# A change to a kernel

A Trainium2 kernel in Tile for eight cores. Each change is traced through the code before it is run; then its result is given, and at the end why.

## The inputs

From the reference program:

~~~python
D_MODEL = 2048
BATCH = 1
SEQ = 256
DEPTH = 2
MLA_HEADS = 8
MLA_Q_LORA = 512
MLA_KV_LORA = 512
MLA_NOPE = 128
MLA_ROPE = 64
MLA_V = 128
MLA_QK = MLA_NOPE + MLA_ROPE
MLSTM_HEADS = 4
MLSTM_DK = 128
MLSTM_DV = 256
MLSTM_CHUNK = 128
CONV_WIDTH = 4
FORGET_BIAS = 3.0
DIL_HEADS = 16
DIL_HEAD_DIM = 128
DIL_PATTERNS = ((128, 1), (512, 4), (2048, 16))
DIL_BLOCK = 128
Q_BLOCK = 128
D_FF = 4 * D_MODEL
ROPE_THETA = 10000.0
NORM_EPS = 1e-6
N_EVEN = (DEPTH + 1) // 2
N_ODD = DEPTH // 2
EVEN_SPLIT_SIZES = (MLA_Q_LORA, MLA_KV_LORA, MLA_ROPE, 2 * MLSTM_HEADS * MLSTM_DK,
                    MLSTM_HEADS * MLSTM_DV, MLSTM_HEADS, MLSTM_HEADS, MLSTM_HEADS * MLSTM_DV)
EVEN_IN = sum(EVEN_SPLIT_SIZES)
EVEN_MIX = MLA_HEADS * MLA_V + MLSTM_HEADS * MLSTM_DV
ODD_MIX = DIL_HEADS * DIL_HEAD_DIM
kernel_name = 'hybrid_mla_mlstm_dilated_trunk'
_drawn_inputs = setup_float32
def setup_float32(seed: int = 0) -> dict:
    key = jax.random.key(0)
    ks = jax.random.split(key, 18)
    f32 = jnp.float32
    res = (2 * DEPTH) ** -0.5
    def dense(k, shape, fan_in, gain=1.0):
        return jax.random.normal(k, shape, f32) * (gain * fan_in ** -0.5)
    def norm_gain(k, shape):
        return 1.0 + 0.05 * jax.random.normal(k, shape, f32)
    return {
        'x': jax.random.normal(ks[0], (BATCH, SEQ, D_MODEL), f32),
        'norm_mix': norm_gain(ks[1], (DEPTH, D_MODEL)),
        'norm_mlp': norm_gain(ks[2], (DEPTH, D_MODEL)),
        'ev_w_in': dense(ks[3], (N_EVEN, D_MODEL, EVEN_IN), D_MODEL),
        'mla_q_norm': norm_gain(ks[4], (N_EVEN, MLA_Q_LORA)),
        'mla_w_uq': dense(ks[5], (N_EVEN, MLA_Q_LORA, MLA_HEADS * MLA_QK), MLA_Q_LORA),
        'mla_kv_norm': norm_gain(ks[6], (N_EVEN, MLA_KV_LORA)),
        'mla_w_ukv': dense(ks[7], (N_EVEN, MLA_KV_LORA, MLA_HEADS * (MLA_NOPE + MLA_V)), MLA_KV_LORA),
        'mlstm_conv_w': dense(ks[8], (N_EVEN, CONV_WIDTH, 2 * MLSTM_HEADS * MLSTM_DK), CONV_WIDTH),
        'mlstm_conv_b': 0.01 * jax.random.normal(ks[9], (N_EVEN, 2 * MLSTM_HEADS * MLSTM_DK), f32),
        'mlstm_b_i': 0.1 * jax.random.normal(ks[10], (N_EVEN, MLSTM_HEADS), f32),
        'mlstm_b_f': FORGET_BIAS + 0.1 * jax.random.normal(ks[11], (N_EVEN, MLSTM_HEADS), f32),
        'ev_w_out': dense(ks[12], (N_EVEN, EVEN_MIX, D_MODEL), EVEN_MIX, res),
        'od_w_qkv': dense(ks[13], (N_ODD, D_MODEL, 3 * ODD_MIX), D_MODEL),
        'od_w_out': dense(ks[14], (N_ODD, ODD_MIX, D_MODEL), ODD_MIX, res),
        'mlp_w1': dense(ks[15], (DEPTH, D_MODEL, D_FF), D_MODEL),
        'mlp_w2': dense(ks[16], (DEPTH, D_FF, D_MODEL), D_FF, res),
        'norm_final': norm_gain(ks[17], (D_MODEL,)),
    }
def setup_float32(seed=0):
    import zlib
    import numpy as np
    out = dict(_drawn_inputs(seed))
    spreads = {}
    factors = {'norm_mix': 4.209,
     'mla_q_norm': 8.0,
     'mla_kv_norm': 8.0,
     'mlstm_conv_b': 200.0,
     'mlstm_b_i': 24.712,
     'mlstm_b_f': 64.0}
    for name, (base, spread) in spreads.items():
        noise = np.random.default_rng([zlib.crc32(name.encode()), seed]).standard_normal(out[name].shape)
        drawn = base * np.exp(spread * noise) if base else spread * noise
        out[name] = __import__('jax').numpy.asarray(drawn.astype(out[name].dtype))
    for name, factor in factors.items():
        out[name] = (out[name] * factor).astype(out[name].dtype)
    return out
def setup_inputs():
    return {k: jnp.asarray(v).astype(jnp.bfloat16) for k, v in setup_float32(0).items()}
~~~

## The kernel

This version passes the check below.

~~~python
import numpy as np
import concourse.bass as bass
from concourse import mybir
BF = mybir.dt.bfloat16
F32 = mybir.dt.float32
F32R = mybir.dt.float32r
AF = mybir.ActivationFunctionType
OP = mybir.AluOpType
AX = mybir.AxisListType
GROUPS = [list(range(8))]
EPS = 1e-6
NEG = -1e30
def input_shard_spec():
    ax = ("core_a", "core_b", "hbm")
    return {
        "mla_w_uq": (None, None, ax),
        "mla_w_ukv": (None, None, ax),
        "ev_w_out": (None, None, ax),
        "od_w_out": (None, None, ax),
        "mlp_w1": (None, None, ax),
        "mlp_w2": (None, ax, None),
    }
def _tables():
    pos = np.arange(256, dtype=np.float32)
    def cs(d):
        half = d // 2
        inv = 10000.0 ** (-np.arange(half, dtype=np.float32) * 2.0 / d)
        ang = pos[:, None] * inv[None, :].astype(np.float32)
        return np.cos(ang), np.sin(ang)
    c32, s32 = cs(64)
    c64, s64 = cs(128)
    cols = []
    for c, s in ((c32, s32), (c64, s64)):
        for h in range(2):
            r = slice(h * 128, h * 128 + 128)
            cols += [c[r], s[r]]
    i = np.arange(128)[:, None]
    j = np.arange(128)[None, :]
    d = i - j
    cnt_diag = (d >= 0) * 1.0 + ((d >= 0) & (d % 4 == 0)) + ((d >= 0) & (d % 16 == 0))
    d2 = d + 128
    cnt_off = (d2 <= 128) * 1.0 + (d2 % 4 == 0) + (d2 % 16 == 0)
    sc = float(np.sqrt(128.0))
    def lg(c):
        return np.where(c > 0, np.log(np.maximum(c, 1e-9)) * sc, NEG)
    cols += [lg(cnt_off), lg(cnt_diag)]
    return np.ascontiguousarray(np.concatenate(cols, axis=1).astype(np.float32))
class Weights:
    def __init__(self, srcs):
        self.srcs, self.chunks, self.ids, self.arrival, self.uses = srcs, [], [], None, 2
    def tile(self, k, o, n=128):
        return self.chunks[k // 8][:, (k % 8) * 256 + o:(k % 8) * 256 + o + n]
class Plan:
    def __init__(self, slots):
        self.now, self.cost, self.dma = 11.0, 0.0, 10.0
        self.slots, self.count, self.free = slots, 0, set()
        self.procs, self.events, self.loads, self.emit_load = [], {}, [], None
    def spawn(self, gen, prio):
        self.procs.append([gen, self.now, prio, None])
    def fire(self, name):
        self.events[name] = self.now + self.cost
    def release(self, ids):
        self.free.update(ids)
    def used(self, w):
        w.uses -= 1
        if w.uses == 0:
            self.release(w.ids)
    def pump(self):
        while self.loads:
            w = self.loads[0]
            n = len(w.srcs)
            if any(i >= 0 and i not in self.free for i in range(self.count - self.slots, self.count - self.slots + n)):
                return
            w.ids = list(range(self.count, self.count + n))
            self.count += n
            self.emit_load(w)
            self.dma = max(self.dma, self.now) + 1.6 * n
            w.arrival = self.dma + 2.0
            self.loads.pop(0)
    def _ready(self, p):
        need = p[3]
        if need is None:
            return p[1]
        if isinstance(need, Weights):
            return None if need.arrival is None else max(p[1], need.arrival)
        if all(e in self.events for e in need):
            return max([p[1]] + [self.events[e] for e in need])
        return None
    def run(self):
        self.pump()
        while self.procs:
            cand = [(r, p) for p in self.procs for r in [self._ready(p)] if r is not None]
            assert cand, "no process can run"
            if min(r for r, _ in cand) > self.now:
                self.now = min(r for r, _ in cand)
            p = min((q for q in cand if q[0] <= self.now), key=lambda q: (q[1][2], q[0]))[1]
            self.cost = 0.0
            try:
                lat, prio, need = next(p[0])
                self.now += self.cost
                p[1], p[3] = self.now + lat, need
                p[2] = p[2] if prio is None else prio
            except StopIteration:
                self.now += self.cost
                self.procs.remove(p)
            self.pump()
def kernel(tc, ins, outs):
    nc = tc.nc
    SYNC = mybir.DependencyInfo(mybir.DependencyClass.Sync, mybir.DependencyReason.DATA)
    pid = nc.sync.partition_id()
    hd = pid // 2
    out = outs[0]
    tab = nc.inline_tensor(_tables())
    from contextlib import ExitStack
    with ExitStack() as es:
        cst = es.enter_context(tc.sbuf_pool(name="cst", bufs=1))
        wp = es.enter_context(tc.sbuf_pool(name="wp", bufs=1))
        act = es.enter_context(tc.sbuf_pool(name="act", bufs=2))
        pp = es.enter_context(tc.psum_pool(name="pp", bufs=4))
        plan = Plan(24)
        recent = []
        def wdma(o, i, cost=1.5):
            ins_ = nc.sync.dma_start(out=o, in_=i)
            acc_ = 0.0
            for prev, c_ in reversed(recent):
                if acc_ >= 2.4:
                    tc.add_manual_dep(ins_.ins, prev.ins.name, SYNC, reason="pace weight loads")
                    break
                acc_ += c_
            recent.append((ins_, cost))
            return ins_
        def chunk():
            return wp.tile([128, 2048], BF, name="wch", tag="wch", bufs=plan.slots)
        x = ins["x"][0]
        win = ins["ev_w_in"][0]
        pa_ = nc.scalar.partition_id()
        pg_ = nc.gpsimd.partition_id()
        pv_ = nc.vector.partition_id()
        c256 = bass.ds(pid * 256, 256)
        c256a = bass.ds(pa_ * 256, 256)
        c256g = bass.ds(pg_ * 256, 256)
        def wcols(off, n):
            return win[:, bass.ds(off, n)].rearrange("(k p) n -> p k n", p=128)
        def k16(t):
            return t[:].rearrange("p (k n) -> p k n", k=16)
        def rows(ap):
            return ap.rearrange("o (k p) -> (o k) p", p=128)
        xn = [chunk() for h in range(2)]
        wA_ = [chunk() for _ in range(5)]
        wA = [k16(t) for t in wA_]
        G0 = cst.tile([24, 128], BF, name="G0")
        G = cst.tile([18, 128], BF, name="G")
        wkg = cst.tile([128, 16, 72], BF, name="wkg")
        T = cst.tile([128, 640], F32, name="T")
        wuq = cst.tile([128, 4, 192], BF, name="wuq")
        wukv = cst.tile([128, 4, 256], BF, name="wukv")
        xs = cst.tile([128, 2, 256], BF, name="xs")
        bif = cst.tile([128, 8], BF, name="bif")
        nc.scalar.dma_start(out=G0[0:16, :], in_=rows(ins["norm_mix"][0:1, :]))
        nc.scalar.dma_start(out=G0[16:20, :], in_=rows(ins["mla_q_norm"][0:1, :]))
        nc.scalar.dma_start(out=G0[20:24, :], in_=rows(ins["mla_kv_norm"][0:1, :]))
        wdma(xn[0][:], x[0:128, :])
        wact = cst.tile([128, 1], F32, name="wact")
        wz = cst.tile([128, 512], BF, name="wz")
        nc.vector.memset(wz[:], 0.0)
        nc.scalar.activation(wact[:], wz[:, 0:1], AF.Exp)
        wdma(wA[0], wcols(pid * 128, 128), 2.9)
        wdma(xn[1][:], x[128:256, :])
        wdma(wkg[:, :, 0:64], win[:, 1024:1088].rearrange("(k p) n -> p k n", p=128), 1.4)
        wdma(wkg[:, :, 64:72], win[:, 3136:3144].rearrange("(k p) n -> p k n", p=128), 0.9)
        nc.scalar.dma_start(out=G[8:12, :], in_=ins["mlstm_conv_w"][0, :, bass.ds(pa_ // 2 * 128, 128)])
        nc.scalar.dma_start(out=G[12:16, :], in_=ins["mlstm_conv_w"][0, :, bass.ds(pa_ // 2 * 128 + 512, 128)])
        nc.scalar.dma_start(out=G[16:17, :], in_=ins["mlstm_conv_b"][0:1, bass.ds(pa_ // 2 * 128, 128)])
        nc.scalar.dma_start(out=G[17:18, :], in_=ins["mlstm_conv_b"][0:1, bass.ds(pa_ // 2 * 128 + 512, 128)])
        wdma(wuq[:], ins["mla_w_uq"][0].rearrange("(k p) n -> p k n", p=128), 1.1)
        wdma(wukv[:], ins["mla_w_ukv"][0].rearrange("(k p) n -> p k n", p=128), 0.8)
        wdma(T[:, 0:128], tab[:, 0:128], 0.2)
        wdma(wA[1], wcols(hd * 128 + 1088, 128), 2.9)
        wdma(wA[2], wcols(hd * 128 + 1600, 128), 2.9)
        wdma(wA[4], wcols(pid * 128 + 2112, 128), 2.9)
        wdma(wA[3], wcols(pid * 128 + 3144, 128), 2.9)
        wdma(xs[:], x[:, c256].rearrange("(h t) n -> t h n", t=128), 0.4)
        wdma(T[:, 128:640], tab[:, 128:640], 0.8)
        hT = [k16(chunk()) for h in range(2)]
        plan.count = 9
        plan.dma = 35.0
        def emit_load(w):
            for src in w.srcs:
                t = chunk()
                for j in range(2):
                    wdma(t[:, j * 1024:(j + 1) * 1024].rearrange("p (k n) -> p k n", k=4),
                         src[j * 512:(j + 1) * 512, :].rearrange("(k p) n -> p k n", p=128), 0.8)
                w.chunks.append(t)
        plan.emit_load = emit_load
        def load_cols(src):
            w = Weights([src[i * 1024:(i + 1) * 1024, :] for i in range(src.shape[0] // 1024)])
            plan.loads.append(w)
            return w
        wo0 = load_cols(ins["ev_w_out"][0])
        w1 = [load_cols(ins["mlp_w1"][0][:, j * 256:(j + 1) * 256]) for j in range(4)]
        w2 = [load_cols(ins["mlp_w2"][0][:, j * 256:(j + 1) * 256]) for j in range(8)]
        wq = [load_cols(ins["od_w_qkv"][0][:, bass.ds(pid * 256 + t * 2048, 256)]) for t in range(3)]
        wo1 = load_cols(ins["od_w_out"][0])
        w1b = [load_cols(ins["mlp_w1"][1][:, j * 256:(j + 1) * 256]) for j in range(4)]
        w2b = [load_cols(ins["mlp_w2"][1][:, j * 256:(j + 1) * 256]) for j in range(8)]
        idf = cst.tile([128, 128], F32, name="idf")
        nc.gpsimd.memset(idf[:], 0.0)
        nc.gpsimd.affine_select(out=idf[:], in_=idf[:], compare_op=OP.not_equal, fill=1.0, base=0,
                                pattern=[[-1, 128]], channel_multiplier=1)
        nc.gpsimd.dma_start(out=G[0:2, :], in_=rows(ins["norm_mlp"][0:1, c256g]))
        nc.gpsimd.dma_start(out=G[2:4, :], in_=rows(ins["norm_mix"][1:2, c256g]))
        nc.gpsimd.dma_start(out=G[4:6, :], in_=rows(ins["norm_mlp"][1:2, c256g]))
        nc.gpsimd.dma_start(out=G[6:8, :], in_=ins["norm_final"][c256g].rearrange("(k p) -> k p", p=128))
        nc.gpsimd.dma_start(out=bif[:, 0:4], in_=ins["mlstm_b_i"][0:1, :].to_broadcast([128, 4]))
        nc.gpsimd.dma_start(out=bif[:, 4:8], in_=ins["mlstm_b_f"][0:1, :].to_broadcast([128, 4]))
        idb = cst.tile([128, 128], BF, name="idb")
        nc.vector.tensor_copy(idb[:], idf[:])
        mhalf = cst.tile([128, 2], F32, name="mhalf")
        nc.vector.memset(mhalf[:], -0.5)
        onesf = cst.tile([128, 1], F32, name="onesf")
        nc.vector.memset(onesf[:], 1.0)
        onesb = cst.tile([128, 1], BF, name="onesb")
        nc.vector.memset(onesb[:], 1.0)
        nones = cst.tile([128, 128], F32, name="nones")
        nc.gpsimd.memset(nones[:], -1.0)
        ntriu = cst.tile([128, 128], F32, name="ntriu")
        nc.gpsimd.affine_select(out=ntriu[:], in_=nones[:], compare_op=OP.is_ge, fill=0.0, base=0,
                                pattern=[[1, 128]], channel_multiplier=-1)
        masks = cst.tile([128, 384], BF, name="masks")
        nc.gpsimd.memset(masks[:, 0:128], 0.0)
        nc.gpsimd.affine_select(out=masks[:, 0:128], in_=masks[:, 0:128], compare_op=OP.is_ge, fill=NEG, base=0,
                                pattern=[[-1, 128]], channel_multiplier=1)
        mcaus, moff, mdiag = masks[:, 0:128], masks[:, 128:256], masks[:, 256:384]
        def mla_tab(h):
            return T[:, h * 64:h * 64 + 32], T[:, h * 64 + 32:h * 64 + 64]
        def dil_tab(h):
            return T[:, 128 + h * 128:192 + h * 128], T[:, 192 + h * 128:256 + h * 128]
        def mm(o, lhsT, rhs, start, stop):
            plan.cost += rhs.shape[-1] * 0.52e-3 + {BF: 0.0, F32R: 0.06}.get(rhs.dtype, rhs.shape[-1] * 0.52e-3 + 0.1)
            return nc.tensor.matmul(o, lhsT=lhsT, rhs=rhs, start=start, stop=stop)
        def transpose(o, i, ident):
            plan.cost += i.shape[0] * 0.6e-3
            return nc.tensor.transpose(o, i, ident)
        def acc(name):
            return pp.tile([128, 512], F32, name=name, tag="acc")
        def tps(name):
            return pp.tile([128, 512], F32, name=name, tag="tps")
        def tpsb(name):
            return pp.tile([128, 1024], BF, name=name, tag="tps")
        def col(name, n=1, dt=F32, bufs=4):
            return act.tile([128, n], dt, name=name, tag=name, bufs=bufs)
        wps = tps("warm")
        for i in range(7):
            mm(wps[:], lhsT=wz[:, 0:128], rhs=wz[:], start=True, stop=True)
        g = cst.tile([128, 42], F32, name="g")
        gps = tpsb("gps")
        nc.tensor.transpose(gps[:, 0:24], G0[:], idb[0:24, 0:24])
        nc.vector.tensor_copy(g[:, 0:24], gps[:, 0:24])
        gq = cst.tile([128, 1], F32, name="gq")
        def late_gains():
            gps = tpsb("gps")
            nc.tensor.transpose(gps[:, 0:18], G[:], idb[0:18, 0:18])
            nc.vector.tensor_copy(g[:, 24:42], gps[:, 0:18])
        biff = cst.tile([128, 2], F32, name="biff")
        def late_bias():
            nc.vector.tensor_copy(biff[:], bif[:].rearrange("p (a h) -> p a h", a=2)[:, :, bass.ds(pv_ // 2, 1)].rearrange("p a o -> p (a o)"))
        def rsqrt_mean(dst, ssq, n):
            nc.vector.tensor_scalar(out=dst, in0=ssq, scalar1=1.0 / n, scalar2=EPS, op0=OP.mult, op1=OP.add)
            nc.gpsimd.tensor_tensor(out=dst, in0=dst, in1=mhalf[:, 0:dst.shape[1]], op=OP.pow)
        def bcast_row(c, name):
            ps = tps("bcps")
            mm(ps[:, 0:128], lhsT=c.to_broadcast([128, 128]), rhs=idf[:], start=True, stop=True)
            r = act.tile([128, 128], F32, name=name, tag=name)
            nc.scalar.copy(r[:], ps[:, 0:128])
            return r
        def bc(ap, shape):
            return ap.unsqueeze(1).to_broadcast(shape)
        def exchange(h, dst, src, gather=True):
            if dst.dtype == BF:
                dst, src = dst.bitcast(F32), src.bitcast(F32)
            with tc.collective(replica_groups=GROUPS, shared_outs=[dst], sems=1, stream=f"h{h}") as cc:
                (s,) = cc.sems
                if gather:
                    cc.remote_dma_broadcast_einops(dst, src, remote_sem=s, repeat="R p f -> S p R f")
                else:
                    cc.remote_dma_broadcast_einops(dst, src, remote_sem=s, rearrange="R p S f -> S p R f")
                cc.wait_inc(s, 16, acquire=[dst])
        def ev_tile(h, n):
            return act.tile([128, 8, n], BF, name=f"ev{h}", tag=f"ev{h}", bufs=2)
        def mine_tile(h, n):
            return act.tile([128, n], BF, name=f"mine{h}", tag=f"mine{h}", bufs=2)
        def stat_into(mine, n, sqs):
            ps = tps("stps")
            for i, sq in enumerate(sqs):
                mm(ps[:, 0:1], lhsT=sq, rhs=onesb[:], start=i == 0, stop=i == len(sqs) - 1)
            nc.vector.tensor_copy(mine[:, n:n + 2].bitcast(F32), ps[:, 0:1])
        def stats_of(ev, n):
            return ev[:, :, n:n + 2].bitcast(F32).rearrange("p r o -> p (r o)")
        r2_, krr, rs0, rsb0, evc, kr_nat, lo_ = {}, {}, {}, {}, {}, {}, {}
        qkraw = cst.tile([128, 2, 3 + 256], F32R, name="qkraw")
        nc.vector.memset(qkraw[:, :, 0:3].bitcast(F32), 0.0)
        dcw = cst.tile([128, 8, 128], F32R, name="dcw")
        wuqr = cst.tile([128, 4, 192], F32R, name="wuqr")
        wukvr = cst.tile([128, 4, 256], F32R, name="wukvr")
        lfs = cst.tile([128, 2], F32, name="lfs")
        lft = cst.tile([128, 2, 2], F32, name="lft")
        gts = cst.tile([128, 2, 2], F32, name="gts")
        kTm = cst.tile([128, 256], BF, name="kTm")
        vm = cst.tile([128, 2, 128], BF, name="vm")
        og, qTm, rhsA = {}, {}, {}
        qkT_, qkrT_ = {}, {}
        va = cst.tile([128, 2, 128], BF, name="va")
        kTd = cst.tile([128, 2, 256], BF, name="kTd")
        vd = cst.tile([128, 2, 256], BF, name="vd")
        minem, xres = {}, {}
        xps, trs = {}, {}
        def idle_pe(n):
            for i in range(n):
                mm(wps[:], lhsT=wz[:, 0:128], rhs=wz[:], start=True, stop=True)
        def do_tr(h, i):
            ps = tpsb("xtp")
            for k in range(8):
                transpose(ps[:, k * 128:(k + 1) * 128], xn[h][:, (8 * i + k) * 128:(8 * i + k + 1) * 128], idb[:])
            xps[h, i] = ps
        def do_hi(h, i):
            tr = act.tile([128, 8, 128], F32, name="tr", tag="tr")
            s_ = slice(8 * i, 8 * i + 8)
            nc.vector.tensor_tensor(out=tr[:], in0=xps[h, i][:].rearrange("p (k t) -> p k t", k=8),
                                    in1=g[:, s_].unsqueeze(2).to_broadcast([128, 8, 128]), op=OP.mult)
            nc.scalar.copy(hT[h][:, s_, :], tr[:])
            trs[h, i] = tr
        def do_lo(h, i, eng):
            if i == 0:
                lo_[h] = act.tile([128, 16, 128], BF, name="lo", tag=f"mp{h}", bufs=1)
            s_ = slice(8 * i, 8 * i + 8)
            eng.tensor_tensor(out=lo_[h][:, s_, :], in0=trs[h, i][:], in1=hT[h][:, s_, :], op=OP.subtract)
        cps = {}
        def do_c(h, i):
            if i == 0:
                cps[h] = acc("ps1")
            src = (hT[h], lo_[h])[i]
            for k in range(16):
                mm(cps[h][:, 0:128], lhsT=wA[0][:, k], rhs=src[:, k], start=i == 0 and k == 0, stop=i == 1 and k == 15)
        def do_cpost(h):
            ps1 = cps[h]
            mine = act.tile([128, 130], F32R, name=f"minec{h}", tag=f"minec{h}", bufs=1)
            sq = act.tile([128, 128], F32, name="sqc", tag="dg")
            nc.scalar.activation(sq[:], ps1[:, 0:128], AF.Square)
            nc.vector.tensor_scalar(out=mine[:, 0:128], in0=ps1[:, 0:128], scalar1=gq[:], scalar2=None, op0=OP.mult)
            sps = tps("stps")
            mm(sps[:, 0:1], lhsT=sq[:], rhs=onesf[:], start=True, stop=True)
            nc.vector.tensor_copy(mine[:, 128:130], sps[:, 0:1].to_broadcast([128, 2]))
            ev = act.tile([128, 8, 130], F32R, name=f"evc{h}", tag=f"ev{h}", bufs=2)
            exchange(h, ev[:], mine[:])
            evc[h] = ev
            plan.fire(f"c{h}")
        xssq = {}
        def do_sq(h):
            xssq[h] = col("ssq")
            sqx = act.tile([128, 2048], BF, name="sqj", tag=f"ev{h}", bufs=2)
            nc.scalar.activation(sqx[:], xn[h][:], AF.Square, accum_out=xssq[h][:])
        def do_rs(h):
            rs = col("rs0")
            rsqrt_mean(rs[:], xssq[h][:], 2048.0)
            rs0[h] = rs
            r2 = col("r2")
            nc.vector.tensor_scalar(out=r2[:], in0=rs[:], scalar1=rs[:], scalar2=1.0 / 512.0, op0=OP.mult, op1=OP.mult)
            r2_[h] = r2
        def do_kg(h):
            ps2 = tps("gkr")
            for i, src in enumerate((hT[h], lo_[h])):
                for k in range(16):
                    mm(ps2[:, 0:72], lhsT=src[:, k], rhs=wkg[:, k], start=i == 0 and k == 0, stop=i == 1 and k == 15)
            nc.vector.scalar_tensor_tensor(
                out=gts[:, :, h:h + 1],
                in0=ps2[:, 64:72].rearrange("p (a n) -> p a n", a=2)[:, :, bass.ds(pv_ // 2, 1)],
                scalar=rs0[h][:], in1=biff[:].unsqueeze(2), op0=OP.mult, op1=OP.add)
            kr = act.tile([128, 64], F32, name="kr", tag="kr")
            nc.vector.tensor_scalar(out=kr[:], in0=ps2[:, 0:64], scalar1=rs0[h][:], scalar2=None, op0=OP.mult)
            kr2 = kr[:].rearrange("p (a n) -> p a n", a=2)
            cos, sin = mla_tab(h)
            ka = act.tile([128, 2, 32], F32, name="ka", tag="ra")
            kb = act.tile([128, 2, 32], F32, name="kb", tag="rb")
            ko = act.tile([128, 64], F32, name="ko", tag="ko")
            nc.gpsimd.tensor_tensor(out=ka[:], in0=kr2, in1=bc(cos, [128, 2, 32]), op=OP.mult)
            nc.gpsimd.tensor_tensor(out=kb[:], in0=kr2, in1=bc(sin, [128, 2, 32]), op=OP.mult)
            nc.gpsimd.tensor_tensor(out=ko[:, 0:32], in0=ka[:, 0], in1=kb[:, 1], op=OP.subtract)
            nc.gpsimd.tensor_tensor(out=ko[:, 32:64], in0=ka[:, 1], in1=kb[:, 0], op=OP.add)
            krr[h] = ko
            plan.fire(f"kr{h}")
        def do_gates():
            f = gts[:, 1, :]
            nc.vector.scalar_tensor_tensor(out=lft[:, 0], in0=f, scalar=-1.0, in1=f, op0=OP.mult, op1=OP.min)
            nc.scalar.activation(lft[:, 0], lft[:, 0], AF.Exp)
            nc.scalar.activation(lft[:, 1], lft[:, 0], AF.Ln, bias=1.0)
            nc.scalar.activation(wact[:], wz[:, 0:1], AF.Exp)
            nc.vector.scalar_tensor_tensor(out=lfs[:], in0=f, scalar=0.0, in1=lft[:, 1], op0=OP.min, op1=OP.subtract)
        def do_conv(h, psqk):
            rsb = rsb0[h]
            c0 = 3 + h * 128
            nc.vector.tensor_tensor(out=qkraw[:, :, c0:c0 + 128], in0=psqk[:, 0:256].rearrange("p (a t) -> p a t", a=2),
                                    in1=bc(rsb[:], [128, 2, 128]), op=OP.mult)
            return c0
        def do_conv2(h, c0):
            psc = tps("conv")
            for a in range(2):
                for j in range(4):
                    mm(psc[:, a * 128:(a + 1) * 128], lhsT=dcw[:, 4 * a + j], rhs=qkraw[:, a, c0 - 3 + j:c0 - 3 + j + 128],
                       start=j == 0, stop=j == 3)
            cv = act.tile([128, 2, 128], F32, name="cv", tag="cv")
            for a in range(2):
                nc.vector.tensor_scalar(out=cv[:, a], in0=psc[:, a * 128:(a + 1) * 128], scalar1=g[:, 40 + a:41 + a], scalar2=None, op0=OP.add)
            tq = act.tile([128, 2, 128], F32, name="tq", tag="tq")
            nc.scalar.activation(tq[:], cv[:], AF.Tanh, scale=0.5)
            q_ = act.tile([128, 128], BF, name="qTm", tag="qTm")
            nc.vector.scalar_tensor_tensor(out=q_[:], in0=tq[:, 0], scalar=1.0, in1=cv[:, 0], op0=OP.add, op1=OP.mult)
            nc.vector.scalar_tensor_tensor(out=kTm[:, h * 128:(h + 1) * 128], in0=tq[:, 1], scalar=1.0, in1=cv[:, 1], op0=OP.add, op1=OP.mult)
            qTm[h] = q_
        def do_v(h):
            ps = tps("psv")
            for k in range(16):
                mm(ps[:, 0:128], lhsT=hT[h][:, k], rhs=wA[4][:, k], start=k == 0, stop=k == 15)
            nc.scalar.mul(vm[:, h], ps[:, 0:128], rs0[h][:])
        def do_o(h):
            ps = tps("pso")
            for k in range(16):
                mm(ps[:, 0:128], lhsT=wA[3][:, k], rhs=hT[h][:, k], start=k == 0, stop=k == 15)
            o_ = act.tile([128, 128], F32, name="og", tag="og", bufs=1)
            nc.vector.tensor_tensor(out=o_[:], in0=ps[:, 0:128], in1=rsb0[h][:], op=OP.mult)
            th = act.tile([128, 128], F32, name="oth", tag="oth")
            nc.scalar.activation(th[:], o_[:], AF.Tanh, scale=0.5)
            og[h] = th
        def until(t):
            return max(0.0, t - plan.now - plan.cost), None, None
        def g_start():
            do_tr(0, 0)
            do_tr(0, 1)
            idle_pe(4)
            do_hi(0, 0)
            do_hi(0, 1)
            do_lo(0, 0, nc.gpsimd)
            do_lo(0, 1, nc.vector)
            do_sq(0)
            do_c(0, 0)
            idle_pe(1)
            do_tr(1, 0)
            do_tr(1, 1)
            do_c(0, 1)
            nc.vector.tensor_copy(gq[:], g[:, bass.ds(pv_ + 16, 1)])
            do_hi(1, 0)
            do_cpost(0)
            do_lo(1, 0, nc.gpsimd)
            do_hi(1, 1)
            do_sq(1)
            do_rs(0)
            late_gains()
            late_bias()
            do_kg(0)
            do_lo(1, 1, nc.vector)
            rsb0[0] = bcast_row(rs0[0][:], "rsb0")
            idle_pe(4)
            do_c(1, 0)
            do_c(1, 1)
            do_cpost(1)
            tc.keep_in_program_order(nc.gpsimd.tensor_copy(wuqr[:], wuq[:]))
            tc.keep_in_program_order(nc.gpsimd.tensor_copy(wukvr[:], wukv[:]))
            do_rs(1)
            do_kg(1)
            rsb0[1] = bcast_row(rs0[1][:], "rsb0")
            do_gates()
            plan.now = 26.0
            plan.fire("gates")
            for j in range(8):
                tc.keep_in_program_order(nc.gpsimd.tensor_scalar(out=dcw[:, j], in0=idf[:], scalar1=g[:, 32 + j:33 + j], scalar2=None, op0=OP.mult))
            plan.release([0, 1, 2])
            psqk = [acc("psqk") for h in range(2)]
            c0s = []
            for j, t in ((0, 26.0), (1, 30.5)):
                for h in range(2):
                    yield until(t)
                    for k in range(16):
                        mm(psqk[h][:, j * 128:(j + 1) * 128], lhsT=wA[1 + j][:, k], rhs=hT[h][:, k], start=k == 0, stop=k == 15)
                    if j == 1:
                        c0s.append(do_conv(h, psqk[h]))
            for h in range(2):
                yield until(32.8)
                do_conv2(h, c0s[h])
                plan.fire(f"qk{h}")
            for h in range(2):
                yield until(33.5)
                do_v(h)
                plan.fire(f"v{h}")
            for h in range(2):
                yield until(36.5)
                do_o(h)
                plan.fire(f"o{h}")
            plan.release(range(3, 9))
            yield until(38.0)
            for h in range(2):
                ps = tpsb("xrt")
                for j in range(2):
                    transpose(ps[:, j * 128:(j + 1) * 128], xs[:, h, j * 128:(j + 1) * 128], idb[:])
                xt = act.tile([128, 2, 128], F32, name=f"xres{h}", tag=f"xres{h}", bufs=2)
                nc.scalar.copy(xt[:], ps[:, 0:256].rearrange("p (a t) -> p a t", a=2))
                xres[h] = xt
            nc.vector.tensor_copy(masks[:, 128:384], T[:, 384:640])
        def pv_transposes(P, h):
            pt = tpsb("ptps")
            for b in range(h + 1):
                transpose(pt[:, b * 128:(b + 1) * 128], P[:, b * 128:(b + 1) * 128], idb[:])
            PT = act.tile([128, 2, 128], BF, name="PT", tag="PT", bufs=6)
            nc.vector.tensor_copy(PT[:, 0:h + 1], pt[:, 0:128 * (h + 1)].rearrange("p (b t) -> p b t", b=h + 1))
            return PT
        def g_mlstm(h):
            yield 0.5, None, ("gates",)
            lf = lfs[:, h:h + 1]
            yield 3.5, None, None
            nk = 128 * (h + 1)
            ps = tps("aps")
            def rowmat(b):
                o = ps[:, b * 128:(b + 1) * 128]
                mm(o, lhsT=gts[:, 0, b:b + 1].to_broadcast([128, 128]), rhs=idf[:], start=True, stop=False)
                mm(o, lhsT=lfs[:, b:b + 1].to_broadcast([128, 128]), rhs=ntriu[:], start=False, stop=b != h)
                if b == 1:
                    mm(o, lhsT=lfs[:, 0:1].to_broadcast([128, 128]), rhs=nones[:], start=False, stop=False)
                if b == h:
                    mm(o, lhsT=idb[:], rhs=mcaus, start=False, stop=True)
            for b in range(h + 1):
                rowmat(b)
            psb = tps("bps")
            mm(psb[:, 0:1], lhsT=ntriu[:], rhs=lf, start=True, stop=h == 0)
            if h == 1:
                mm(psb[:, 0:1], lhsT=nones[:], rhs=lfs[:, 0:1], start=False, stop=True)
            mx = col("mx")
            nc.vector.tensor_reduce(out=mx[:], in_=ps[:, 0:nk], axis=AX.X, op=OP.max)
            nmx = col("nmx")
            nc.vector.tensor_scalar(out=nmx[:], in0=mx[:], scalar1=0.0, scalar2=-1.0, op0=OP.max, op1=OP.mult)
            p = act.tile([128, 256], F32, name="pm", tag="pm")
            nc.scalar.activation(p[:, 0:nk], ps[:, 0:nk], AF.Exp, bias=nmx[:])
            fl = col("fl")
            nc.vector.tensor_scalar(out=fl[:], in0=psb[:, 0:1], scalar1=nmx[:], scalar2=85.0, op0=OP.add, op1=OP.min)
            nc.scalar.activation(fl[:], fl[:], AF.Exp)
            yield 3.0, None, (f"qk{h}",)
            yield 3.2, None, None
            pss = tps("sps")
            mm(pss[:, 0:nk], lhsT=qTm[h][:], rhs=kTm[:, 0:nk], start=True, stop=True)
            W = act.tile([128, 256], F32, name="Wm", tag="Wm")
            den = col("den")
            nc.vector.scalar_tensor_tensor(out=W[:, 0:nk], in0=pss[:, 0:nk], scalar=0.25 * 128.0 ** -0.5, in1=p[:, 0:nk],
                                           op0=OP.mult, op1=OP.mult, accum_out=den[:])
            nc.vector.scalar_tensor_tensor(out=den[:], in0=den[:], scalar=-1.0, in1=den[:], op0=OP.mult, op1=OP.max)
            nc.vector.tensor_tensor(out=den[:], in0=den[:], in1=fl[:], op=OP.max)
            nc.vector.reciprocal(den[:], den[:])
            Wb = act.tile([128, 256], BF, name="Wb", tag="Wb")
            nc.vector.tensor_scalar(out=Wb[:, 0:nk], in0=W[:, 0:nk], scalar1=den[:], scalar2=0.5, op0=OP.mult, op1=OP.mult)
            yield 1.8, None, (f"v{h}",)
            WT = pv_transposes(Wb, h)
            yield 0.6, None, (f"o{h}",)
            yield 1.0, None, None
            pso = tps("hps")
            for b in range(h + 1):
                mm(pso[:, 0:128], lhsT=vm[:, b], rhs=WT[:, b], start=b == 0, stop=b == h)
            nc.vector.scalar_tensor_tensor(out=minem[h][:, 128:256], in0=og[h][:], scalar=1.0, in1=pso[:, 0:128], op0=OP.add, op1=OP.mult)
            plan.fire(f"mlstm{h}")
        def softmax(psS, nk, scale):
            mx = col("smx")
            nc.vector.tensor_reduce(out=mx[:], in_=psS[:, 0:nk], axis=AX.X, op=OP.max)
            nc.vector.tensor_scalar(out=mx[:], in0=mx[:], scalar1=-scale, scalar2=None, op0=OP.mult)
            p = act.tile([128, 256], BF, name="pa", tag="pa", bufs=4)
            den = col("sden")
            nc.scalar.activation(p[:, 0:nk], psS[:, 0:nk], AF.Exp, bias=mx[:], scale=scale, accum_out=den[:])
            nc.vector.reciprocal(den[:], den[:])
            nc.vector.tensor_scalar(out=p[:, 0:nk], in0=p[:, 0:nk], scalar1=den[:], scalar2=None, op0=OP.mult)
            return p
        def g_mla(h):
            yield 0.0, None, (f"c{h}", f"kr{h}")
            yield (24.5 if h == 0 else 30.0) - plan.now, None, None
            ev = evc[h]
            ssq = col("ssqc", 2)
            nc.vector.tensor_reduce(out=ssq[:], in_=ev[:, :, 128:129].bitcast(F32).rearrange("p (a r) o -> p a (r o)", a=2), axis=AX.X, op=OP.add)
            rs = rs0[h]
            rr = col("rr", 2)
            nc.vector.tensor_scalar(out=rr[:], in0=ssq[:], scalar1=r2_[h][:], scalar2=EPS, op0=OP.mult, op1=OP.add)
            nc.gpsimd.tensor_tensor(out=rr[:], in0=rr[:], in1=mhalf[:, 0:2], op=OP.pow)
            nc.vector.tensor_scalar(out=rr[:], in0=rr[:], scalar1=rs[:], scalar2=None, op0=OP.mult)
            ps = acc("psq")
            for k in range(4):
                mm(ps[:, 0:192], lhsT=ev[:, k, 0:128], rhs=wuqr[:, k], start=k == 0, stop=k == 3)
            for k in range(4):
                mm(ps[:, 192:448], lhsT=ev[:, 4 + k, 0:128], rhs=wukvr[:, k], start=k == 0, stop=k == 3)
            qk = act.tile([128, 2, 128], F32, name="qkn", tag="qkn")
            qr = ps[:, 128:192].rearrange("p (a n) -> p a n", a=2)
            cos, sin = mla_tab(h)
            ra = act.tile([128, 2, 32], F32, name="ra", tag="ra")
            rb = act.tile([128, 2, 32], F32, name="rb", tag="rb")
            ro = act.tile([128, 64], F32, name="ro", tag="ro")
            nc.scalar.mul(qk[:, 0], ps[:, 0:128], rr[:, 0:1])
            nc.vector.scalar_tensor_tensor(out=ra[:], in0=qr, scalar=rr[:, 0:1], in1=bc(cos, [128, 2, 32]), op0=OP.mult, op1=OP.mult)
            nc.vector.scalar_tensor_tensor(out=rb[:], in0=qr, scalar=rr[:, 0:1], in1=bc(sin, [128, 2, 32]), op0=OP.mult, op1=OP.mult)
            nc.scalar.mul(qk[:, 1], ps[:, 192:320], rr[:, 1:2])
            nc.vector.tensor_tensor(out=ro[:, 0:32], in0=ra[:, 0], in1=rb[:, 1], op=OP.subtract)
            nc.vector.tensor_tensor(out=ro[:, 32:64], in0=ra[:, 1], in1=rb[:, 0], op=OP.add)
            nc.scalar.mul(va[:, h], ps[:, 320:448], rr[:, 1:2])
            yield 1.5, None, None
            tp = tps("mtp")
            transpose(tp[:, 0:128], qk[:, 0], idf[:])
            transpose(tp[:, 128:256], qk[:, 1], idf[:])
            transpose(tp[0:64, 256:384], krr[h][:], idf[:])
            transpose(tp[0:64, 384:512], ro[:], idf[:])
            qkT = cst.tile([128, 2, 128], F32R, name=f"qkT{h}")
            qkrT = cst.tile([64, 2, 128], F32R, name=f"qkrT{h}")
            nc.scalar.copy(qkT[:], tp[:, 0:256].rearrange("p (a t) -> p a t", a=2))
            nc.vector.tensor_copy(qkrT[:], tp[0:64, 256:512].rearrange("p (a t) -> p a t", a=2))
            qkT_[h], qkrT_[h] = qkT, qkrT
            yield 0.9, None, (() if h == 0 else ("kTa",))
            nk = 128 * (h + 1)
            S = tps("Sa")
            for b in range(h + 1):
                o = S[:, b * 128:(b + 1) * 128]
                mm(o, lhsT=qkT[:, 0], rhs=qkT_[b][:, 1], start=True, stop=False)
                mm(o, lhsT=qkrT[:, 1], rhs=qkrT_[b][:, 0], start=False, stop=b != h)
                if b == h:
                    mm(o, lhsT=idb[:], rhs=mcaus, start=False, stop=True)
            if h == 0:
                plan.fire("kTa")
            p = softmax(S, nk, 192.0 ** -0.5)
            yield 2.0, None, None
            PT = pv_transposes(p, h)
            yield 0.6, None, None
            pso = tps("oa")
            for b in range(h + 1):
                mm(pso[:, 0:128], lhsT=va[:, b], rhs=PT[:, b], start=b == 0, stop=b == h)
            nc.scalar.copy(minem[h][:, 0:128], pso[:, 0:128])
            plan.fire(f"mla{h}")
        EX = 4.2
        def send_x(h, xt, gi):
            mine = mine_tile(h, 258)
            for j in range(2):
                nc.vector.tensor_scalar(out=mine[:, j * 128:(j + 1) * 128], in0=xt[:, j], scalar1=g[:, gi + j:gi + j + 1],
                                        scalar2=None, op0=OP.mult)
            sq = act.tile([128, 2, 128], BF, name="sqx", tag="sqx")
            nc.scalar.activation(sq[:], xt[:], AF.Square)
            return mine, sq
        def send_x2(h, mine, sq):
            stat_into(mine, 256, [sq[:, 0], sq[:, 1]])
            ev = ev_tile(h, 258)
            exchange(h, ev[:], mine[:])
            plan.dma = max(plan.dma, plan.now) + 1.5
            return ev
        def g_out(h, ev, ws, kmap, gi):
            yield EX, h, ws
            ps = acc("pso")
            for m in range(2):
                for i in range(16):
                    k, src = kmap(i, ev)
                    mm(ps[:, m * 128:(m + 1) * 128], lhsT=ws.tile(k, m * 128), rhs=src, start=i == 0, stop=i == 15)
            plan.used(ws)
            xt = act.tile([128, 2, 128], F32, name=f"xres{h}", tag=f"xres{h}", bufs=2)
            nc.vector.tensor_tensor(out=xt[:], in0=ps[:, 0:256].rearrange("p (a t) -> p a t", a=2), in1=xres[h][:], op=OP.add)
            xres[h] = xt
            mine, sq = send_x(h, xt, gi)
            yield 1.0, None, None
            return send_x2(h, mine, sq)
        def g_mlp(h, ev, wa, wb):
            yield EX, 10 + h, wa[0]
            ssq = col("ssqx")
            nc.vector.tensor_reduce(out=ssq[:], in_=stats_of(ev, 256), axis=AX.X, op=OP.add)
            rs = col("rs2")
            nc.vector.tensor_scalar(out=rs[:], in0=ssq[:], scalar1=1.0 / 2048.0, scalar2=EPS, op0=OP.mult, op1=OP.add)
            nc.vector.reciprocal(rs[:], rs[:])
            ht = act.tile([128, 8, 128], BF, name=f"hid{h}", tag=f"hid{h}", bufs=1)
            for b in range(2):
                ps = acc("hps")
                for m in range(4):
                    mc = b * 4 + m
                    yield 0.0, None, wa[mc // 2]
                    for k in range(16):
                        mm(ps[:, m * 128:(m + 1) * 128], lhsT=wa[mc // 2].tile(k, mc % 2 * 128),
                           rhs=ev[:, k // 2, (k % 2) * 128:(k % 2) * 128 + 128], start=k == 0, stop=k == 15)
                    if m % 2 == 1:
                        plan.used(wa[mc // 2])
                r = act.tile([128, 512], F32, name="relu", tag="relu", bufs=3)
                nc.scalar.activation(r[:], ps[:], AF.Relu)
                nc.vector.tensor_tensor(out=ht[:, b * 4:b * 4 + 4], in0=r[:].rearrange("p (m t) -> p m t", m=4),
                                        in1=r[:].rearrange("p (m t) -> p m t", m=4), op=OP.mult)
            rs2b = bcast_row(rs[:], "rs2b")
            yield 1.3, None, None
            mp = act.tile([128, 8, 256], BF, name=f"mp{h}", tag=f"mp{h}", bufs=1)
            for b in range(4):
                ps = acc("pps")
                for m in range(4):
                    mc = b * 4 + m
                    if m % 2 == 0:
                        yield 0.0, None, wb[mc // 2]
                    for k in range(8):
                        mm(ps[:, m * 128:(m + 1) * 128], lhsT=wb[mc // 2].tile(k, mc % 2 * 128), rhs=ht[:, k], start=k == 0, stop=k == 7)
                    if m % 2 == 1:
                        plan.used(wb[mc // 2])
                dst = mp[:, 2 * b:2 * b + 2, :].rearrange("p a n -> p (a n)")
                if b % 2 == 0:
                    nc.scalar.copy(dst, ps[:])
                else:
                    nc.vector.tensor_copy(dst, ps[:])
            ev = ev_tile(h, 256)
            exchange(h, ev[:], mp[:], gather=False)
            plan.dma = max(plan.dma, plan.now) + 1.5
            yield EX + 0.6, h, None
            ps = tps("sum")
            for r in range(8):
                mm(ps[:, 0:256], lhsT=idb[:], rhs=ev[:, r], start=r == 0, stop=r == 7)
            xt = act.tile([128, 2, 128], F32, name=f"xres{h}", tag=f"xres{h}", bufs=2)
            nc.vector.tensor_tensor(out=xt[:], in0=ps[:, 0:256].rearrange("p (a t) -> p a t", a=2),
                                    in1=bc(rs2b[:], [128, 2, 128]), op=OP.mult)
            nc.vector.tensor_tensor(out=xt[:], in0=xt[:], in1=xres[h][:], op=OP.add)
            xres[h] = xt
            return xt
        def g_dil(h, ev):
            yield EX, h, wq[0]
            ssq = col("ssqx")
            nc.vector.tensor_reduce(out=ssq[:], in_=stats_of(ev, 256), axis=AX.X, op=OP.add)
            rs = col("rsd")
            rsqrt_mean(rs[:], ssq[:], 2048.0)
            ps = acc("qkps")
            psv = acc("vps")
            for j, dst in enumerate((ps[:, 0:256], ps[:, 256:512], psv[:, 0:256])):
                if j:
                    yield 0.0, None, wq[j]
                for k in range(16):
                    mm(dst, lhsT=ev[:, k // 2, (k % 2) * 128:(k % 2) * 128 + 128], rhs=wq[j].tile(k, 0, 256), start=k == 0, stop=k == 15)
                plan.used(wq[j])
                if j == 1:
                    cos, sin = dil_tab(h)
                    da = act.tile([128, 4, 2, 64], F32, name="da", tag="relu", bufs=3)
                    db = act.tile([128, 4, 2, 64], F32, name="db", tag="relu", bufs=3)
                    qkr = act.tile([128, 4, 128], BF, name="qkr", tag="qkn")
                    nc.vector.scalar_tensor_tensor(out=da[:].rearrange("p a b n -> p (a b) n"), in0=ps[:].rearrange("p (a n) -> p a n", n=64),
                                                   scalar=rs[:], in1=bc(cos, [128, 8, 64]), op0=OP.mult, op1=OP.mult)
                    nc.vector.scalar_tensor_tensor(out=db[:].rearrange("p a b n -> p (a b) n"), in0=ps[:].rearrange("p (a n) -> p a n", n=64),
                                                   scalar=rs[:], in1=bc(sin, [128, 8, 64]), op0=OP.mult, op1=OP.mult)
                    nc.vector.tensor_tensor(out=qkr[:, :, 0:64], in0=da[:, :, 0], in1=db[:, :, 1], op=OP.subtract)
                    nc.vector.tensor_tensor(out=qkr[:, :, 64:128], in0=da[:, :, 1], in1=db[:, :, 0], op=OP.add)
                if j == 2:
                    nc.scalar.mul(vd[:, h], psv[:, 0:256], rs[:])
            yield 0.3, None, None
            tp = tpsb("dtp")
            for a in range(4):
                transpose(tp[:, a * 128:(a + 1) * 128], qkr[:, a], idb[:])
            qT = act.tile([128, 2, 128], BF, name="qTd", tag="qTa")
            nc.scalar.copy(qT[:], tp[:, 0:256].rearrange("p (a t) -> p a t", a=2))
            nc.vector.tensor_copy(kTd[:, :, h * 128:(h + 1) * 128], tp[:, 256:512].rearrange("p (a t) -> p a t", a=2))
            nk = 128 * (h + 1)
            mine = mine_tile(h, 256)
            yield 0.9, None, (() if h == 0 else ("kTd",))
            P = []
            for a in range(2):
                S = tps("Sd")
                mm(S[:, 0:nk], lhsT=qT[:, a], rhs=kTd[:, a, 0:nk], start=True, stop=False)
                mm(S[:, 0:nk], lhsT=idb[:], rhs=masks[:, 256:384] if h == 0 else masks[:, 128:384], start=False, stop=True)
                P.append(softmax(S, nk, 128.0 ** -0.5))
            if h == 0:
                plan.fire("kTd")
            PT = []
            for a in range(2):
                yield 1.9 if a == 0 else 0.5, None, None
                PT.append(pv_transposes(P[a], h))
            for a in range(2):
                yield 0.5 if a == 0 else 0.3, None, None
                pso = tps("od")
                for b in range(h + 1):
                    mm(pso[:, 0:128], lhsT=vd[:, b, a * 128:(a + 1) * 128], rhs=PT[a][:, b], start=b == 0, stop=b == h)
                nc.scalar.copy(mine[:, a * 128:(a + 1) * 128], pso[:, 0:128])
            ev = ev_tile(h, 256)
            exchange(h, ev[:], mine[:])
            plan.dma = max(plan.dma, plan.now) + 1.5
            return ev
        def g_final(h, xt):
            xg = act.tile([128, 2, 128], BF, name="xg", tag="qTa")
            for j in range(2):
                nc.vector.tensor_scalar(out=xg[:, j], in0=xt[:, j], scalar1=g[:, 30 + j:31 + j], scalar2=None, op0=OP.mult)
            sq = act.tile([128, 2, 128], BF, name="sqx", tag="sqx")
            nc.scalar.activation(sq[:], xt[:], AF.Square)
            yield 1.0, None, None
            tp = tpsb("ftp")
            for j in range(2):
                transpose(tp[:, j * 128:(j + 1) * 128], xg[:, j], idb[:])
            mine = mine_tile(h, 258)
            nc.vector.tensor_copy(mine[:, 0:256], tp[:, 0:256])
            ev = send_x2(h, mine, sq)
            yield EX, None, None
            ssq = col("ssqx")
            nc.vector.tensor_reduce(out=ssq[:], in_=stats_of(ev, 256), axis=AX.X, op=OP.add)
            rs = col("rsf")
            rsqrt_mean(rs[:], ssq[:], 2048.0)
            o = act.tile([128, 8, 256], BF, name="o", tag=f"mp{h}", bufs=1)
            nc.vector.tensor_scalar(out=o[:], in0=ev[:, :, 0:256], scalar1=rs[:], scalar2=None, op0=OP.mult)
            nc.sync.dma_start(out=out[0, h * 128:(h + 1) * 128, :], in_=o[:].rearrange("p r n -> p (r n)"))
        def kmap0(i, ev):
            return (i, ev[:, i, 0:128]) if i < 8 else (i, ev[:, i - 8, 128:256])
        def kmap1(i, ev):
            return i, ev[:, i // 2, (i % 2) * 128:(i % 2) * 128 + 128]
        def g_half(h):
            minem[h] = mine_tile(h, 256)
            yield 0.0, h, (f"mla{h}", f"mlstm{h}")
            ev = ev_tile(h, 256)
            exchange(h, ev[:], minem[h][:])
            plan.dma = max(plan.dma, plan.now) + 1.5
            ev = yield from g_out(h, ev, wo0, kmap0, 24)
            xt = yield from g_mlp(h, ev, w1, w2)
            mine, sq = send_x(h, xt, 26)
            yield 1.0, h, None
            ev = send_x2(h, mine, sq)
            ev = yield from g_dil(h, ev)
            ev = yield from g_out(h, ev, wo1, kmap1, 28)
            xt = yield from g_mlp(h, ev, w1b, w2b)
            yield from g_final(h, xt)
        with tc.manual_schedule(engines={mybir.EngineType.PE, mybir.EngineType.Activation, mybir.EngineType.DVE}):
            for h in range(2):
                plan.spawn(g_half(h), h)
            plan.spawn(g_start(), 5)
            for h in range(2):
                plan.spawn(g_mla(h), 2 + h)
                plan.spawn(g_mlstm(h), 2 + h)
            plan.run()
~~~

## The check

Each version is built for the chip and then run in the instruction-level simulator with its race detector on. The run must end, and the outputs must be finite and agree with the reference within bounds. A version can fail by a data race, a semaphore race, a deadlock, NaN or inf, wrong values, a read of memory that it has not written, or a refusal by the build. The simulator fills memory that was never written with NaN and refuses most reads of bytes that still belong to an earlier tile. Tile gives a tile its slot at its first write; tiles of one tag take their slots in the order in which the code first writes them, while other ready work may be reordered; a deadlock over slots is found when the kernel is built. The race detector takes semaphore waits and drains, with what follows from them, as order. Queue order serves between TensorE's matmuls and transposes, except in the row-tile case below; on another engine it does not order a compute instruction's write after an earlier compute instruction's read, whatever the distance. It also counts as data races, when nothing orders them, two engines on one PSUM bank and 32-partition quadrant, reads included; two matmuls from different row tiles of one tiling mode into one bank and quadrant; and two Pool instructions in which different Q7 cores both read or both write the same 16 partitions, the cores being counted from each operand's start partition. A wait on an engine's compute instruction covers its earlier compute instructions. Most reads of SBUF or PSUM bytes last written under another tensor's name are refused, padding included.

## Change 1, to the kernel above

~~~diff
--- before.py
+++ after.py
@@ -347,6 +347,9 @@
             sq = act.tile([128, 128], F32, name="sqc", tag="dg")
             nc.scalar.activation(sq[:], ps1[:, 0:128], AF.Square)
             nc.vector.tensor_scalar(out=mine[:, 0:128], in0=ps1[:, 0:128], scalar1=gq[:], scalar2=None, op0=OP.mult)
+            return mine, sq
+        def do_cpost2(h, ms):
+            mine, sq = ms
             sps = tps("stps")
             mm(sps[:, 0:1], lhsT=sq[:], rhs=onesf[:], start=True, stop=True)
             nc.vector.tensor_copy(mine[:, 128:130], sps[:, 0:1].to_broadcast([128, 2]))
@@ -447,31 +450,33 @@
             do_tr(1, 1)
             do_c(0, 1)
             nc.vector.tensor_copy(gq[:], g[:, bass.ds(pv_ + 16, 1)])
+            sqc = do_cpost(0)
             do_hi(1, 0)
-            do_cpost(0)
+            do_cpost2(0, sqc)
             do_lo(1, 0, nc.gpsimd)
             do_hi(1, 1)
-            do_sq(1)
             do_rs(0)
             late_gains()
             late_bias()
             do_kg(0)
+            rsb0[0] = bcast_row(rs0[0][:], "rsb0")
             do_lo(1, 1, nc.vector)
-            rsb0[0] = bcast_row(rs0[0][:], "rsb0")
-            idle_pe(4)
+            do_sq(1)
+            plan.now = 23.0
+            yield until(24.2)
             do_c(1, 0)
             do_c(1, 1)
-            do_cpost(1)
-            tc.keep_in_program_order(nc.gpsimd.tensor_copy(wuqr[:], wuq[:]))
-            tc.keep_in_program_order(nc.gpsimd.tensor_copy(wukvr[:], wukv[:]))
+            do_cpost2(1, do_cpost(1))
+            nc.scalar.copy(wuqr[:], wuq[:])
+            nc.scalar.copy(wukvr[:], wukv[:])
+            yield until(27.5)
             do_rs(1)
             do_kg(1)
             rsb0[1] = bcast_row(rs0[1][:], "rsb0")
             do_gates()
-            plan.now = 26.0
             plan.fire("gates")
             for j in range(8):
-                tc.keep_in_program_order(nc.gpsimd.tensor_scalar(out=dcw[:, j], in0=idf[:], scalar1=g[:, 32 + j:33 + j], scalar2=None, op0=OP.mult))
+                nc.vector.tensor_scalar(out=dcw[:, j], in0=idf[:], scalar1=g[:, 32 + j:33 + j], scalar2=None, op0=OP.mult)
             plan.release([0, 1, 2])
             psqk = [acc("psqk") for h in range(2)]
             c0s = []
@@ -574,7 +579,7 @@
             return p
         def g_mla(h):
             yield 0.0, None, (f"c{h}", f"kr{h}")
-            yield (24.5 if h == 0 else 30.0) - plan.now, None, None
+            yield max(0.0, (26.5 if h == 0 else 31.0) - plan.now), None, None
             ev = evc[h]
             ssq = col("ssqc", 2)
             nc.vector.tensor_reduce(out=ssq[:], in_=ev[:, :, 128:129].bitcast(F32).rearrange("p (a r) o -> p a (r o)", a=2), axis=AX.X, op=OP.add)
~~~

### Trace

1. Hunks, in the diff's order.
 - Hunk 1: `do_cpost` is cut in two. The first half computes `sq` (tag `dg`) and `mine[:, 0:128]`. `do_cpost2` does the `stps` matmul (tag `tps`), `mine[:, 128:130]`, `evc[h]` (tag `ev{h}`), the exchange, and `plan.fire(f"c{h}")`.
 - Hunk 2, order: `do_cpost(0)` moves before `do_hi(1, 0)`. `do_sq(1)` moves after `do_lo(1, 1, ...)`. `bcast_row` for `rsb0[0]` moves earlier. `idle_pe(4)` is removed.
 - Hunk 2, planner: `plan.now = 23.0; yield until(24.2)` is inserted before `do_c(1, 0)`, `yield until(27.5)` is inserted before `do_rs(1)`, and `plan.now = 26.0` goes away.
 - Hunk 2, engines: the copies into `wuqr` and `wukvr` go from GpSimd to `nc.scalar.copy`, and the eight `dcw` writes go from GpSimd to VectorE.
 - Hunk 3: `g_mla`'s delay becomes `max(0.0, (26.5 if h == 0 else 31.0) - plan.now)`.

2. Split `do_cpost`, h = 0. `gq` is written by `nc.vector.tensor_copy(gq[:], g[:, bass.ds(pv_ + 16, 1)])` on the line before `sqc = do_cpost(0)`, and `g[:, 0:24]` is filled before the schedule begins. `ps1 = cps[0]` is complete after `do_c(0, 1)`. `mine, sq` travel through the return value, so `do_cpost2` reads the same tiles. `mine[:, 0:130]` is fully written before `exchange`. This closes.

3. PSUM tag `tps`, 4 slots. First writes in order: `warm`, `gps`, `xtp`(0,0), `xtp`(0,1), `xtp`(1,0), `xtp`(1,1), `stps`, and so on. Does `wps` still have a use that blocks a slot? Its last use is now `idle_pe(1)`, ahead of `do_tr(1, 0)`, so its slot is freed earlier than before. `xtp`(1,1) can take the slot of `gps`. `stps` takes the slot of `xtp`(0,0) or (0,1), both read by `do_hi(0, ·)` much earlier on VectorE. No cycle arises.

4. Tag `ev1`, 2 slots. `sqj` from `do_sq(1)` is still first written before `evc[1]`. `do_rs(1)` reads `xssq[1]` after `do_sq(1)`. `tr` for (1,1) is written by `do_hi(1, 1)` before `do_lo(1, 1)` reads it. These close.

5. Engine changes. `nc.scalar.copy(wuqr[:], wuq[:])` reads SBUF bf16 and writes SBUF float32r, which ScalarE can do. `tensor_scalar` on VectorE with `idf` and the pointer scalar `g[:, 32 + j:33 + j]` is legal: all operands start at partition 0, and `g[:, 24:42]` comes from `late_gains()` earlier in the same process. The readers of `dcw` sit in `do_conv2`, later in the same generator. Closed for `dcw`.

6. `wuqr` and `wukvr` have their reader in another generator: `g_mla` has `rhs=wuqr[:, k]` and `rhs=wukvr[:, k]`. In the old code both writes came before the first `yield` of `g_start`, so no `g_mla` body could be traced ahead of them. Now they follow `yield until(24.2)`. Can `g_mla(0)` be resumed in that gap? Its guard is `yield 0.0, None, (f"c{h}", f"kr{h}")`. `c0` is fired by `do_cpost2(0, sqc)` and `kr0` by `do_kg(0)`, both before the new yield. The events therefore do not keep it back; only planner time and priority could.

7. Planner state at the first yield. All processes are spawned at `now` = 11.0. `g_half(0)` and `g_half(1)` run first and wait on `mla`/`mlstm`. The `g_mla` and `g_mlstm` processes (priority 2 and 3) run to their first yields at no cost. Then `g_start` (priority 5) runs with `plan.cost` = 0. Cost of its first segment:
 - 32 transposes at 128 × 0.0006 = 0.0768: 2.458.
 - `idle_pe(4)` plus `idle_pe(1)`: 5 × 0.266 = 1.331.
 - `do_c(0, 0)` and `do_c(0, 1)`: 32 × 0.0666 = 2.130.
 - the `stps` matmul in F32, one column: 0.101.
 - `do_kg(0)`: 32 × 72 × 0.00052 = 1.198.
 - `bcast_row`, F32, 128 columns: 0.233.
 The sum is about 7.45. The transpose in `late_gains` calls `nc.tensor.transpose` directly and adds nothing.

8. The yield itself. `plan.now = 23.0` does not clear `plan.cost`. `until(24.2)` returns `max(0.0, 24.2 - 23.0 - 7.45)` = 0. `run` then does `self.now += self.cost`, giving 30.45, and `p[1]` of `g_start` is 30.45. The planner clock has jumped past both 24.2 and 26.5.

9. Next choice in `run`. `g_mla(0)` has events at about 17 (`c0`) and 18.2 (`kr0`), so its ready time is at most 18.3. `g_start` is ready at 30.45. `g_half` and `g_mlstm` lack their events, and `g_mla(1)` lacks `c1`. Both candidates satisfy `q[0] <= self.now`, and `key=lambda q: (q[1][2], q[0])` compares priority first: 2 beats 5. `g_mla(0)` resumes and yields `max(0.0, 26.5 - 30.45)` = 0, so its ready time is 30.45.

10. Does `g_start` get its turn now? The candidates are (2, 30.45) and (5, 30.45), so `g_mla(0)` is chosen again. It runs to its next yield, `yield 1.5, None, None`, tracing on the way `mm(ps[:, 0:192], lhsT=ev[:, k, 0:128], rhs=wuqr[:, k], ...)` for k = 0..3 and the four `wukvr` matmuls. At this point the only code naming these tiles is `wuqr = cst.tile(...)` and `wukvr = cst.tile(...)`; neither has a write. The `nc.scalar.copy` lines are traced only when `g_start` resumes afterwards.

11. Could dependency tracking put the copy first anyway? Dependencies come from the access history in trace order, so a later write becomes a write after read: the copy must wait for the matmuls. PE is also under `tc.manual_schedule`, which holds the traced order. `tc.keep_in_program_order` is gone and would not have helped, since the writes themselves are traced later. Thus the matmuls read `wuqr` and `wukvr` with no bytes ever written under those names. In the simulator that memory is NaN, and a slot is given only at first write. No deadlock comes first: `ev` depends only on `exchange(0, ...)`, already issued.

12. Other reads of that same body. `r2_[0]` and `rs0[0]` come from `do_rs(0)`, `krr[0]` from `do_kg(0)`, and `T[:, 0:64]` from an early DMA; all precede. `g_mla(1)` needs `c1` and `kr1`, fired after the copies, so only h = 0 is hit. At `yield until(27.5)`, `gts` and `lfs` are guarded by `gates`, fired after `do_gates()`.

13. Weighing. The split, tags and engine moves hold. The one fault is deterministic, because the planner runs at build time: with `plan.cost` still at 7.45, the clock becomes 30.45 and priority 2 traces the projection matmuls of `g_mla(0)` ahead of the only writes of `wuqr` and `wukvr`. The forecast is a read of memory that was never written. A NaN or a build refusal is a less direct naming of the same event.

Verdict before the run: it reads memory that it has not written, or goes out of bounds (chance of passing: 4 in 100).

### Result

The version read memory that it had not written, or went out of bounds.

~~~text
concourse.bass_interp.WorkerFailure: Worker process crashed during simulation: 1 (exit code 1), 2 (exit code 1), 3 (exit code 1), 4 (exit code 1), 5 (exit code 1), 7 (exit code 1), 8 (exit code 1)
Worker 1 raised RuntimeError: Attempt to read data for sbuf tensor wuqr_202 (id: 38) accessed memory that's uninitialized
(The other workers' errors are in this exception's `raised`, and on stderr.)
~~~

## Trying a fix

Step 10 found it: worker 1's uninitialized read of `wuqr_202` (id 38) is `g_mla(0)`'s matmul on `wuqr`, traced before the copy. The repair must tie that body to both copies; an event does so at any planner clock, so both copies stay on ScalarE where the change put them.

~~~diff
--- before.py
+++ after.py
@@ -470,4 +470,5 @@
             nc.scalar.copy(wuqr[:], wuq[:])
             nc.scalar.copy(wukvr[:], wukv[:])
+            plan.fire("wr")
             yield until(27.5)
             do_rs(1)
@@ -579,5 +580,5 @@
             return p
         def g_mla(h):
-            yield 0.0, None, (f"c{h}", f"kr{h}")
+            yield 0.0, None, (f"c{h}", f"kr{h}", "wr")
             yield max(0.0, (26.5 if h == 0 else 31.0) - plan.now), None, None
             ev = evc[h]
~~~

`g_mla(0)` can resume only at `yield until(27.5)`, after both copies are traced, so its matmuls wait for written bytes. The new interleaving puts its body before `do_kg(1)`: `ra`, `rb` and `acc` tiles are used up within their segments, so their slots return. `g_start` waits for nothing from `g_mla`, so the event makes no cycle. `xres` is still traced before `g_out`, whose 4.2 delay follows `mlstm0`. The residual risk is a race or slot deadlock that the early read hid. Chance of passing: 86 in 100.

The patched version passed the check.

The run confirms that the event closes the read: both copies are now traced before any `g_mla` body, and no race or slot deadlock followed; the patched version was not run on a chip. It cures the fault. By the code, `until(24.2)` still returns 0 at `plan.cost` of about 7.45, so the 24.2 and 26.5 that the change set hold nothing back. Clearing the cost beside `plan.now = 23.0` is another place to mend.

## Why change 1 failed

The deciding rule comes from the code: the planner fixes trace order at build time, and dependencies follow trace order, so a write traced later is ordered behind the read. The kernel before the change had both copies ahead of `g_start`'s first `yield`, where no other generator could come between.

A chip would be harmed too: by the code's order the projection would multiply by whatever bytes lay there (not run).

The trace in hindsight. The forecast was right. Steps 8 to 10 decided it, and they hold. The cost recounts to 2.458 + 1.331 + 2.130 + 0.101 + 1.198 + 0.233 = 7.451.

Step 12 is false in "needs `c1` and `kr1`, fired after the copies": `c1` is fired inside `do_cpost2(1, do_cpost(1))`, before the copies. Only `kr1` comes after them, from `do_kg(1)`. It still keeps `g_mla(1)` back, so that conclusion stands.

Step 3's choice of which freed slot each `xtp` and `stps` takes is a guess that nothing rested on. The result settles step 13's doubt: the refusal came as an uninitialized read. The patched version leaves the planner's clock as step 8 has it and adds only an event, so its pass bears out that tracing both copies before the body is enough to remove the fault. The guard was missing before the change too, and did no harm while the copies came ahead of the first `yield`.

To carry over. When a change puts a yield ahead of a write to a shared tile under a build-time planner, check that every reader in another generator is still traced after the write. An event fired after the write ensures this at any planner clock; otherwise the clock and the priorities must be worked out. Recompute the planner's clock with the cost already accumulated at that yield.
